# A change to a kernel

A Trainium2 kernel in Tile. Each change is traced through the code before it is run; then its result is given, and at the end why.

## The inputs

From the reference program:

~~~python
D_MODEL = 1024
BATCH = 1
SEQ = 1024
DEPTH = 1
DEC_BATCH = 1
DEC_SEQ = 32
PAST_LEN = 512
CHUNK = 64
Q_BLOCK = 128
PLE_DIM = 256
EPS = 1e-6
A_HEADS = D_MODEL // 128
A_DIM = 64
A_VDIM = 2 * A_DIM
R_HEADS = D_MODEL // 128
R_DK = 64
R_DV = 128
ROPE_BASE = 10000.0
D_FF = -(-8 * D_MODEL // (3 * 256)) * 256
IN_WIDTHS = (
    A_HEADS * 2 * A_DIM,
    A_HEADS * 2 * A_DIM,
    A_HEADS * A_VDIM,
    R_HEADS * R_DK,
    R_HEADS * R_DK,
    R_HEADS * R_DV,
    R_HEADS * R_DV,
    D_MODEL,
    D_MODEL,
)
IN_WIDTH = sum(IN_WIDTHS)
kernel_name = "diffattn_retention_gated_stream_step"
_drawn_inputs = setup_inputs
def setup_inputs(seed: int = 0) -> dict:
    key = jax.random.key(seed)
    ks = jax.random.split(key, 24)
    f32 = jnp.float32
    def nrm(k, shape, s):
        return jax.random.normal(k, shape, f32) * s
    def gain(k, shape):
        return 1.0 + 0.02 * jax.random.normal(k, shape, f32)
    return {
        "x_prompt": nrm(ks[0], (BATCH, SEQ, D_MODEL), 1.0),
        "x_sample": nrm(ks[1], (DEC_BATCH, DEC_SEQ, D_MODEL), 1.0),
        "cache_attn_k": nrm(ks[2], (DEPTH, DEC_BATCH, PAST_LEN, A_HEADS, 2 * A_DIM), 1.0),
        "cache_attn_v": nrm(ks[3], (DEPTH, DEC_BATCH, PAST_LEN, A_HEADS, A_VDIM), 1.0),
        "state_ret": nrm(ks[4], (DEPTH, DEC_BATCH, R_HEADS, R_DK, R_DV), 0.5),
        "p_prompt": nrm(ks[5], (DEPTH, BATCH, SEQ, PLE_DIM), 1.0),
        "p_sample": nrm(ks[6], (DEPTH, DEC_BATCH, DEC_SEQ, PLE_DIM), 1.0),
        "w_in": nrm(ks[7], (DEPTH, D_MODEL, IN_WIDTH), D_MODEL ** -0.5),
        "g_mix_norm": gain(ks[8], (DEPTH, D_MODEL)),
        "g_q_norm": gain(ks[9], (DEPTH, A_DIM)),
        "g_k_norm": gain(ks[10], (DEPTH, A_DIM)),
        "lam_q": nrm(ks[11], (DEPTH, 2, A_DIM), 0.1),
        "lam_k": nrm(ks[12], (DEPTH, 2, A_DIM), 0.1),
        "g_sub_norm": gain(ks[13], (DEPTH, A_VDIM)),
        "g_ret_norm": gain(ks[14], (DEPTH, R_HEADS, R_DV)),
        "w_o": nrm(ks[15], (DEPTH, D_MODEL, D_MODEL), D_MODEL ** -0.5),
        "g_ffn_norm": gain(ks[16], (DEPTH, D_MODEL)),
        "w_ff_gate": nrm(ks[17], (DEPTH, D_MODEL, D_FF), D_MODEL ** -0.5),
        "w_ff_up": nrm(ks[18], (DEPTH, D_MODEL, D_FF), D_MODEL ** -0.5),
        "w_ff_down": nrm(ks[19], (DEPTH, D_FF, D_MODEL), D_FF ** -0.5),
        "g_ple_norm": gain(ks[20], (DEPTH, D_MODEL)),
        "w_ple": nrm(ks[21], (DEPTH, PLE_DIM, D_MODEL), PLE_DIM ** -0.5),
        "w_ple_gate": nrm(ks[22], (DEPTH, D_MODEL, D_MODEL), D_MODEL ** -0.5),
    }
def setup_inputs(seed=0):
    import zlib
    import numpy as np
    out = dict(_drawn_inputs(seed))
    spreads = {}
    factors = {'g_q_norm': 6.523,
     'lam_k': 8.0,
     'g_sub_norm': 6.88,
     'g_ret_norm': 8.0,
     'g_ffn_norm': 4.478,
     'g_ple_norm': 8.0}
    for name, (base, spread) in spreads.items():
        noise = np.random.default_rng([zlib.crc32(name.encode()), seed]).standard_normal(out[name].shape)
        drawn = base * np.exp(spread * noise) if base else spread * noise
        out[name] = __import__('jax').numpy.asarray(drawn.astype(out[name].dtype))
    for name, factor in factors.items():
        out[name] = (out[name] * factor).astype(out[name].dtype)
    return out
~~~

## The kernel

This version passes the check below. Parts that the changes do not touch are left out, as marked.

~~~python
import math
from contextlib import ExitStack
import numpy as np
import concourse.bass as bass
import concourse.bass_isa as bass_isa
import concourse.tile as tile
from concourse import mybir
from concourse._compat import with_exitstack
F32 = mybir.dt.float32
F16 = mybir.dt.float16
BF16 = mybir.dt.bfloat16
I32 = mybir.dt.int32
AF = mybir.ActivationFunctionType
ALU = mybir.AluOpType
AX = mybir.AxisListType
PSUM = bass.MemoryType.PSUM
ABSMAX = bass_isa.ReduceOp.absmax
P = 128
D = 1024
KD = D // P
T = 1056
TP = 1024
TS = 32
NT = 9
H = 8
FF = 2816
NF = FF // P
PAST = 512
CH = 352
NCH = 3
NW = 4
WIDTH = (352, 352, 176, 176)
START = (0, 352, 704, 880)
NS = 13
EPS = 1e-6
LAM_INIT = 0.8 - 0.6 * math.exp(-0.3 * 0)
NEG = -3.0e38
LAG = 4
NQ = 6
FAR = 4
MARGIN = 0.3
def _f(x):
    return float(x)
LAT = 0.13
def V(n, f=1.0, x=0.0):
    return {"V": 0.07 + x + f * n / 960.0}
def S(n, x=0.0):
    return {"S": 0.1 + x + n / 1200.0}
def G(n, x=0.0):
    return {"G": 0.15 + x + 0.0021 * n}
def M(us):
    return {"M": us}
def DM(mb):
    return {"D": mb * 2.9}
def either(*ds):
    out = {}
    for d in ds:
        out.update(d)
    return out
class Flow:
    def __init__(self, buffers):
        self.free = {e: 0.0 for e in "MVSGD"}
        self.buffers = {k: [0.0] * n for k, n in buffers.items()}
        self.waiting = {k: [] for k in buffers}
        self.events, self.sleepers = {}, {}
        self.ready, self.n, self.now = [], 0, 0.0
    def add(self, gen, prio=0, at=None):
        self.n += 1
        self._step([gen, prio, self.n, self.now if at is None else at, None, False], None)
    def _step(self, c, value):
        while True:
# ... lines 72 to 86 left out
            if kind == "get":
                pool = self.buffers[key]
                if not pool:
                    self.waiting[key].append(c)
                    return
                t = min(pool)
                pool.remove(t)
                c[3] = max(c[3], t + LAT)
# ... lines 95 to 112 left out
            elif kind == "prio":
                c[1] = key
            elif kind == "delay":
                c[3] += key
            elif kind == "wait":
# ... lines 118 to 121 left out
    def run(self):
        while self.ready:
            best = None
            for c in self.ready:
                for e, us in c[4].items():
                    start = max(c[3], self.free[e])
                    k = (start + 0.0 if len(c[4]) == 1 else start + 0.3 * us, c[1], c[2])
                    if best is None or k < best[0]:
                        best = (k, c, e, start, us)
            _, c, e, start, us = best
            self.ready.remove(c)
            self.free[e] = start + us
            c[3] = start + us + (0.0 if e == "M" else LAT)
            self._step(c, e)
        assert not self.sleepers and not any(self.waiting.values())
def iter_later(key, us):
    yield ("delay", us)
    yield ("put", key)
def drain(gen):
    spec = next(gen, None)
    while spec is not None:
        try:
            spec = gen.send(next(iter(spec)) if isinstance(spec, dict) else None)
        except StopIteration:
            return
# ... lines 147 to 173 left out
):
    nc = tc.nc
    DT = tc.tile_pool
# ... lines 177 to 179 left out
    pw_d = dram.tile([KD, P, T], F32, name="pw_d")
    x1_d = dram.tile([KD, P, T], F32, name="x1_d")
    mix_d = dram.tile([H, P, 2, T], F16, name="mix_d")
    a_d = dram.tile([NF - NS, P, 2, T], F16, name="a_d")
    def sm(n, tag, bufs=2, dt=F32):
        return small.tile([P, n], dt, tag=tag, name=tag, bufs=bufs)
    def p2of(out, src, n, tag, norm=False):
        c = sm(n, tag + "c")
        yield V(n)
        nc.vector.tensor_scalar(out=c, in0=src, scalar1=1e-6 if tag == "gn" else 1e-36 if norm else 1e-18,
                                scalar2=1e36 if norm else 1e18, op0=ALU.max, op1=ALU.min)
        yield V(n)
        if norm:
            nc.vector.tensor_scalar(out=out.bitcast(I32), in0=c.bitcast(I32), scalar1=1, scalar2=0x7F800000,
                                    op0=ALU.logical_shift_right, op1=ALU.bitwise_and)
            return
        nc.vector.tensor_scalar(out=out.bitcast(I32), in0=c.bitcast(I32), scalar1=0x7F800000,
                                scalar2=None, op0=ALU.bitwise_and)
    cst_sb = const.tile([P, 3, P], F32, name="cst_sb")
    id32 = cst_sb[:, 0, :]
    cmask = cst_sb[:, 1, :]
    ones32 = cst_sb[:, 2, :]
    ones16 = ones32.bitcast(BF16).rearrange("p (c t) -> p c t", t=2)[:, :, 1]
    neghalf = const.tile([P, 4], F32, name="neghalf")
    nc.vector.memset(neghalf, -0.5)
    gcol_sb = const.tile([P, 3, KD], F32, name="gcol_sb")
    gS = const.tile([P, 3, KD], F32, name="gS")
    gd = const.tile([P, 3], F32, name="gd")
    mixun = const.tile([P, H], F32, name="mixun")
# ... lines 209 to 211 left out
    def stage():
        return stg.tile([P, 2 * T], F32, tag="st", name="st")
    def wtile():
        return wpool.tile([P, 3 * NF * P], F16, tag="w", name="w")
    def spread_max(amax, n, tag, at_bank=None):
        if at_bank is None:
            yield ("wait", "id")
        key, pool = at_bank or ("o", ps_o)
        yield ("get", key)
        yield M(0.1)
        pt = pool.tile([P, 512], F32, tag=key, name="mt")
        nc.tensor.transpose(out=pt[0:n, 0:P], in_=amax, identity=id32)
        yield V(P)
        mc = sm(1, tag + "mc")
# ... lines 226 to 228 left out
        else:
            yield V(n)
            row = sm(n, tag + "mr")[0:n]
            nc.vector.tensor_scalar(out=row, in0=id32[0:n, 0:n], scalar1=mc[0:n], scalar2=None, op0=ALU.mult)
        yield M(0.1)
        nc.tensor.matmul(out=pt[:, P:P + n], lhsT=ones32[0:n], rhs=row, start=True, stop=True)
        return pt[:, P:P + n]
    def weight_scale(amax, n, gi, tag, pool=True, norm=False, total=False, at_bank=None):
        p2 = sm(n, tag + "p2", 3)
        if total:
            if at_bank is None:
                yield ("wait", "id")
            key, psum = at_bank or ("o", ps_o)
            yield ("get", key)
            yield M(0.06)
            ps = psum.tile([P, 512], F32, tag=key, name="mt")[:, 0:1]
# ... lines 245 to 270 left out
    def weight_scale_now(amax, n, gi, tag):
        g = weight_scale(amax, n, gi, tag)
        try:
            while True:
                next(g)
        except StopIteration as e:
            return e.value
    pending = []
    def step():
        if pending:
            pending.pop(0)()
    def norm_steps(acc, dg, tag, split, late=0, W=CH):
        pending.extend([lambda: None] * late)
        B = W // 4
        box = []
        def first():
            ps = pss.tile([P, 512], F32, tag="ss", name="ss")
# ... lines 288 to 299 left out
        def second():
            ps, d = box
            nc.tensor.matmul(out=ps[:, 0:W], lhsT=ones32[0:B], rhs=d[0:B], start=True, stop=True)
            split(ps[:, 0:W])
        pending.extend((first, second))
    def split_x(g, xhi, xlo, xf, k, rs, gi):
        nc.vector.scalar_tensor_tensor(out=g, in0=xf, scalar=gS[:, gi, k:k + 1], in1=rs, op0=ALU.mult, op1=ALU.mult)
        nc.scalar.copy(xhi, g)
        eng = nc.gpsimd if k % 2 else nc.vector
        eng.tensor_tensor(out=xlo, in0=g, in1=xhi, op=ALU.subtract)
    def square_sum(pool, xf, k0, k1, acc, W=CH):
        for k in range(k0, k1):
            sq = acc if k == 0 else pool.tile([P, W], F32, tag="sq", name="sq")
            nc.scalar.activation(sq, xf(k), AF.Square)
            if k:
                nc.vector.tensor_tensor(out=acc, in0=acc, in1=sq, op=ALU.add)
    ENG = {"V": nc.vector, "S": nc.scalar, "G": nc.gpsimd}
    def copy(e, out, in_):
        (nc.scalar.copy if e == "S" else ENG[e].tensor_copy)(out, in_)
    at = [0]
    def load_block_steps(src, w, b, gi, tag, rowf, out, tail=False, due=None, late=None, hold=None):
        yield ("get", "st")
        st = stage()[:, 0:KD * 256].rearrange("p (k c) -> p k c", k=KD)
# ... lines 323 to 395 left out
    def mm3(ps, wh, wl, ah, al, first, last):
        nc.tensor.matmul(out=ps, lhsT=wh, rhs=ah, start=first, stop=False)
        nc.tensor.matmul(out=ps, lhsT=wh, rhs=al, start=False, stop=False)
        nc.tensor.matmul(out=ps, lhsT=wl, rhs=ah, start=False, stop=last)
    def pair_tile():
        return wtile()[:, 0:KD * 1024].rearrange("p (k a c) -> p k a c", k=KD, a=2), [None, None]
    def load_pair(srcs, gi, tag, rowf=None):
        w, d = pair_tile()
        for b in range(2):
            drain(load_block_steps(srcs[b], w, b, gi, tag, rowf, d, True))
        return w, d
    with ExitStack() as pa:
        xh = xh_pool.tile([P, KD, 2, T], F16, tag="xh", name="xh")
        ca = pa.enter_context(DT(name="ca", bufs=1))
        xs = ca.tile([P, KD, 2 * TS], F16, name="xs")
        id16 = ca.tile([P, P], F16, name="id16")
        mrow = ca.tile([P, P], BF16, name="mrow")
        nc.vector.memset(mrow, 0.0)
        nc.vector.memset(mrow[0:1, 0:64], 1.0)
        mneg = ca.tile([P, 64], BF16, name="mneg")
        nc.vector.memset(mneg, 0.0)
        nc.vector.memset(mneg[0:1], NEG)
        dec_sb = ca.tile([P, H, 2], F32, name="dec_sb")
        gqk = ca.tile([P, 2, P], F32, name="gqk")
        qkp2 = ca.tile([P, 2], F32, name="qkp2")
        scs = ca.tile([P, 1], F32, name="scs")
        kun = ca.tile([P, 1], F32, name="kun")
        kbound = ca.tile([P, 1], F32, name="kbound")
        lam = ca.tile([P, 1], F32, name="lam")
        nlam = ca.tile([P, 1], F32, name="nlam")
        lsc = ca.tile([P, 1], F32, name="lsc")
        lun = ca.tile([P, 1], F32, name="lun")
        gsub = ca.tile([P, P], F32, name="gsub")
        mb_a = ca.tile([P, 1], F32, name="mb_a")
        hp = pa.enter_context(DT(name="hp", bufs=1))
        wk = pa.enter_context(DT(name="wk", bufs=2))
# ... lines 432 to 434 left out
        ps_o = pa.enter_context(DT(name="ps_o", bufs=3, space=PSUM))
        cs_sb = hp.tile([P, NT, 2, 32], F32, name="cs_sb")
        kT = hp.tile([P, 4, T], F16, name="kT")
        vh = hp.tile([P, NT, 2, P], F16, name="vh")
        oa = hp.tile([P, NQ, P], F32, name="oa")
        qk = hp.tile([P, NQ, P], F32, name="qk")
        qz = [hp.tile([P, P], F32, name="qz%d" % j) for j in range(2)]
        for j in range(2):
            nc.gpsimd.memset(qz[j][64:128], 0.0)
        S2 = hp.tile([P, 2, P], F32, name="S2")
        nc.gpsimd.memset(S2[64:128], 0.0)
        s02 = hp.tile([P, 2, P], F32, name="s02")
        suz = hp.tile([P, 4, P], F32, name="suz")
# ... lines 448 to 452 left out
        gsc = ca.tile([P, 3], F32, name="gsc")
# ... lines 454 to 470 left out
        def const_c():
            yield DM(0.2)
            nc.sync.dma_start(out=cst_sb, in_=cst)
            yield ("delay", 2.0)
            yield ("set", "id")
            yield ("wait", ("x", 0))
            yield V(P)
            nc.vector.tensor_copy(id16, id32)
        def const_g():
# ... lines 480 to 483 left out
            for j in range(2):
# ... lines 485 to 487 left out
                pt = ps_o.tile([P, 512], F32, tag="o", name="t")
# ... lines 489 to 493 left out
        def const_b():
# ... lines 495 to 497 left out
            rows_sb = wk.tile([P, 3, P], F32, tag="th", name="th").rearrange("p a c -> p (a c)")
            lam_sb = wk.tile([P, 2, P], F32, tag="z", name="z", bufs=3)
# ... lines 500 to 565 left out
        def norm_x(i):
            R = P if i < NT - 1 else TS
# ... lines 568 to 583 left out
            sq = pp_.tile([P, 1024], F32, tag="p", name="xsq")
# ... lines 585 to 599 left out
            for b in range(2):
                yield ("get", "o")
                yield M(0.45)
                pt = ps_o.tile([P, 512], F32, tag="o", name="t").rearrange("p (b c) -> p b c", b=4)[:, :, 0:R]
                for k in range(4):
                    nc.tensor.transpose(out=pt[:, k], in_=xf[0:R, (4 * b + k) * P:(4 * b + k + 1) * P], identity=id32[0:R, 0:R])
                if b:
                    yield ("put", "xc")
                    xdone.append(i)
                    if len(xdone) == NT:
                        yield ("put", "w")
                ks = slice(4 * b, 4 * b + 4)
                hi, lo = [xh[:, ks, a, i * P:i * P + P] if i < NT - 1 else xs[:, ks, a * TS:(a + 1) * TS] for a in range(2)]
                g = yield either(S(4 * R), V(4 * R))
                copy(g, hi, pt)
                yield V(4 * R)
                nc.vector.tensor_tensor(out=lo, in0=pt, in1=hi, op=ALU.subtract)
                yield ("put", "o")
            yield ("set", ("x", i))
        def project(w, ps, i, s):
# ... lines 620 to 631 left out
            for g in range(4):
                yield M(0.44)
                gs = slice(g * P, g * P + P)
                c0 = g * 2 * TS
                for k in range(KD):
                    last = k == KD - 1
                    for a in (1, 0) if last else (0, 1):
                        nc.tensor.matmul(out=ps[:, c0:c0 + (2 - a) * TS], lhsT=w[:, k, a, gs], rhs=xs[:, k, 0:(2 - a) * TS],
                                         start=(k == 0 and a == 0), stop=(last and a == 0))
        def fold(i, ps):
# ... lines 642 to 645 left out
            su = wk.tile([P, 4, TS], F32, tag="su", name="su", bufs=1)
            psv = ps[:, 0:8 * TS].rearrange("p (g a c) -> p g a c", g=4, a=2)
            nc.scalar.copy(su, psv[:, :, 1])
            yield V(P)
            nc.vector.tensor_tensor(out=suz[:, :, 0:TS], in0=psv[:, :, 0], in1=su, op=ALU.add)
            yield M(0.5)
            for g in range(4):
                nc.tensor.transpose(out=ps[:, g * P:g * P + P], in_=suz[:, g], identity=id32)
            yield ("put", "su")
            return ps, "pj"
        def rms_small(ss, R, n, tag):
            yield G(0, 0.5 + 0.2 * n)
            r = sm(n, tag + "r", 6)
            nc.gpsimd.tensor_scalar(out=ss[0:R], in0=ss[0:R], scalar1=EPS, scalar2=None, op0=ALU.add)
            nc.gpsimd.tensor_tensor(out=r[0:R], in0=ss[0:R], in1=neghalf[0:R, 0:n], op=ALU.pow)
            return r
        def prep_head_a(h, w, e):
# ... lines 663 to 670 left out
            gr = hp.tile([P, P], F32, tag="grn", name="grn", bufs=2)
# ... lines 672 to 679 left out
        def cache_steps(h, dA, e):
# ... lines 681 to 686 left out
            nc.sync.dma_start(out=vc, in_=cv[h])
            yield ("delay", 6.0)
            am = sm(2, "cam")
            due = h * NT + NT - 1
            yield ("get", "p")
            sq = pp_.tile([P, 1024], F32, tag="p", name="csq").bitcast(BF16)
            for m, (n, src) in enumerate(((1024, st[:, 0:1024]), (512, st[:, 1024:1536]))):
                yield ("prio", 2 if due - at[0] > FAR else -2)
                yield S(n, 0.24)
                nc.scalar.activation(sq[:, 0:n], src, AF.Square, accum_out=am[:, m:m + 1])
            yield ("put", "p")
            yield ("get", "o")
            yield M(0.06)
            pt = ps_o.tile([P, 512], F32, tag="o", name="mt")[:, 0:2]
# ... lines 701 to 729 left out
            kcs = hp.tile([P, 4, PAST], F16, tag="kcs", name="kcs")
            vcs = hp.tile([P, 4, 2, P], F16, tag="vcs", name="vcs")
            for m in range(2):
                yield ("prio", 2 if due - at[0] > FAR else -2)
                yield S(512, 0.08)
                nc.scalar.activation(kcs[:, m], kc[:, m], AF.Copy, scale=s[:, 0:1])
                yield V(512, 1.0, 0.06)
                nc.vector.scalar_tensor_tensor(out=kcs[:, 2 + m], in0=kc[:, m], scalar=s[:, 0:1], in1=kcs[:, m],
                                               op0=ALU.mult, op1=ALU.subtract)
            yield S(512, 0.08)
            nc.scalar.activation(vcs[:, :, 0], vc, AF.Copy, scale=s[:, 1:2])
            yield V(512, 1.0, 0.06)
            nc.vector.scalar_tensor_tensor(out=vcs[:, :, 1], in0=vc, scalar=s[:, 1:2], in1=vcs[:, :, 0],
                                           op0=ALU.mult, op1=ALU.subtract)
            e.update(kcs=kcs, vcs=vcs, sc=sc, kre=kre, do_s=do_s, vsc=vsc)
            yield ("put", "st")
            yield ("set", ("cache", h))
        def attend(key, i, R, q4, sblocks, masked, vblocks, NK, sc_ap, do_ap):
            pm, Z = [], sm(2, "Z", 6)
            nm = sm(2, "nm", 6)
            nb = sm(2, "nb", 6)
            for ms in ((0, 1),) if NK <= 512 else ((0,), (1,)):
                yield ("get", "sc")
                yield M(len(ms) * (2 * NK / 2400.0 + 0.03))
                ps = ps_s.tile([P, 1024], F32, tag="sc", name="sc")
                for m in ms:
# ... lines 756 to 761 left out
                if m:
                    yield ("put", "q4")
                    yield ("set", ("s",) + key)
                yield V(NK * len(ms))
                mc = slice(ms[0], m + 1)
                pv = ps[0:R, 0:512 * len(ms)].rearrange("p (m c) -> p m c", m=len(ms))[:, :, 0:NK] if NK <= 512 else ps[0:R, 0:NK]
                nc.vector.tensor_reduce(out=nm[0:R, mc], in_=pv, axis=AX.X, op=ALU.max, negate=True)
                g = yield either(V(1, 1.0, 0.06), G(1, 0.2))
                ENG[g].tensor_scalar(out=nb[0:R, mc], in0=nm[0:R, mc], scalar1=sc_ap[0:R], scalar2=None, op0=ALU.mult)
                for m in ms:
                    yield ("get", "p")
                    yield S(NK, 0.14)
                    pt = pp_.tile([P, 1024], F32, tag="p", name="p")
                    if NK % P and not m:
                        nc.gpsimd.memset(pt[:, NK:NK + P - NK % P], 0.0)
                    p0 = 512 * ms.index(m)
                    nc.scalar.activation(pt[0:R, 0:NK], ps[0:R, p0:p0 + NK], AF.Exp, bias=nb[0:R, m:m + 1], scale=sc_ap[0:R],
                                         accum_out=Z[0:R, m:m + 1])
                    pm.append(pt)
                yield ("put", "sc")
            yield V(2)
            rz = sm(2, "rz", 6)
            nc.vector.reciprocal(rz[0:R], Z[0:R])
            yield V(1, 1.0, 0.06)
            cz = sm(1, "cz", 6)
            nc.vector.scalar_tensor_tensor(out=cz[0:R], in0=rz[0:R, 1:2], scalar=nlam[0:R], in1=Z[0:R, 0:1],
                                           op0=ALU.mult, op1=ALU.mult)
            p0, p1 = pm[0][0:R, 0:NK], pm[1][0:R, 0:NK]
            yield V(NK, 1.0, 0.06)
            nc.vector.scalar_tensor_tensor(out=p0, in0=p1, scalar=cz[0:R], in1=p0, op0=ALU.mult, op1=ALU.add)
            yield ("put", "p")
            yield V(1)
            dz = sm(1, "dz", 6)
            nc.vector.tensor_tensor(out=dz[0:R], in0=rz[0:R, 0:1], in1=do_ap[0:R], op=ALU.mult)
            nb_ = len(vblocks)
            yield ("get", "aT")
            aT = wk.tile([P, 2, 8, P], F16, tag="aT", name="aT")
            for j0 in range(0, nb_, 4):
                js = range(j0, min(j0 + 4, nb_))
                yield ("get", "o")
                yield M(0.107 * len(js))
                pt = ps_o.tile([P, 512], F32, tag="o", name="t").rearrange("p (b c) -> p b c", b=4)
                for j in js:
                    n = vblocks[j][0]
                    nc.tensor.transpose(out=pt[0:n, j - j0, 0:R], in_=pm[0][0:R, j * P:j * P + n], identity=id32[0:R, 0:R])
                if js[-1] == nb_ - 1:
                    yield ("put", "p")
                n, nj = vblocks[js[-1]][0], len(js)
                hi = aT[0:n, 0, j0:j0 + nj, 0:R]
                g = yield either(S(nj * R, 0.05), V(nj * R, 1.0, 0.06))
                if g == "S":
                    nc.scalar.activation(hi, pt[0:n, 0:nj, 0:R], AF.Copy, scale=lsc[0:n])
                else:
                    nc.vector.tensor_scalar(out=hi, in0=pt[0:n, 0:nj, 0:R], scalar1=lsc[0:n], scalar2=None, op0=ALU.mult)
                yield V(nj * R, 1.0, 0.06)
                nc.vector.scalar_tensor_tensor(out=aT[0:n, 1, j0:j0 + nj, 0:R], in0=pt[0:n, 0:nj, 0:R], scalar=lsc[0:n], in1=hi,
                                               op0=ALU.mult, op1=ALU.subtract)
                yield ("put", "o")
            yield ("get", "o")
            yield M(0.165 * nb_)
            po = ps_o.tile([P, 512], F32, tag="o", name="po")[0:R, 0:P]
            for j in range(nb_):
                n, v_hi, v_lo = vblocks[j]
                nc.tensor.matmul(out=po, lhsT=aT[0:n, 0, j, 0:R], rhs=v_hi, start=(j == 0), stop=False)
                nc.tensor.matmul(out=po, lhsT=aT[0:n, 0, j, 0:R], rhs=v_lo, start=False, stop=False)
            for j in range(nb_):
                n, v_hi, v_lo = vblocks[j]
                nc.tensor.matmul(out=po, lhsT=aT[0:n, 1, j, 0:R], rhs=v_hi, start=False, stop=(j == nb_ - 1))
            yield ("put", "aT")
            yield ("set", ("av",) + key)
            u = key[0] * NT + i
# ... lines 833 to 836 left out
            of = wk.tile([P, P], F32, tag="of", name="of")
            nc.scalar.activation(of[0:R], po, AF.Copy, scale=dz[0:R])
            yield ("put", "o")
            yield S(P, 0.0)
            sq = wk.tile([P, P], F32, tag="sqj", name="sqj", bufs=1)
            ss = sm(1, "oss", 6)
            nc.scalar.activation(sq[0:R], of[0:R], AF.Square, scale=_f(P ** -0.5), accum_out=ss[0:R])
            r = yield from rms_small(ss, R, 1, "oa")
            yield V(P, 1.0, 0.06)
# ... lines 846 to 848 left out
        def rotary(h, i, R, zr):
# ... lines 850 to 853 left out
            ta = wk.tile([P, 2, 2, 32], F32, tag="ta", name="ta")
# ... lines 855 to 857 left out
            tb = wk.tile([P, 2, 2, 32], F32, tag="tb", name="tb")
            sinb = cs_sb[0:R, i, 1].unsqueeze(1).unsqueeze(1).broadcast_to([R, 2, 2, 32])
            nc.gpsimd.tensor_tensor(out=tb[0:R], in0=zrv[0:R], in1=sinb, op=ALU.mult)
            yield G(64)
            nc.gpsimd.tensor_tensor(out=qkv[0:R, :, 0], in0=ta[0:R, :, 0], in1=tb[0:R, :, 1], op=ALU.subtract)
            yield G(64)
            nc.gpsimd.tensor_tensor(out=qkv[0:R, :, 1], in0=ta[0:R, :, 1], in1=tb[0:R, :, 0], op=ALU.add)
        def values(h, i, R, ps, kv, zr, dA, e, buf, key):
            yield ("prio", -1)
            t0 = i * P
            yield S(P, 0.05)
            nc.scalar.activation(kv[0:R, 1], ps[0:R, 256:384], AF.Copy, scale=dA[1][0:R])
            if h and i < NT - 1:
                yield ("wait", ("av", h - 1, NT - 2))
            vs_ = _f(2.0 ** -20) if i < NT - 1 else e["vsc"][0:R]
            yield S(P)
            nc.scalar.activation(vh[0:R, i, 0], ps[0:R, 256:384], AF.Copy, scale=vs_)
            for b in range(2):
                yield S(64, 0.05)
                nc.scalar.activation(zr[0:R, 64 - 64 * b:128 - 64 * b], ps[0:R, 384 + 64 * b:448 + 64 * b], AF.Copy,
                                     scale=e["ddec"][0:R, b:b + 1])
            yield V(P)
            nc.vector.scalar_tensor_tensor(out=vh[0:R, i, 1], in0=ps[0:R, 256:384], scalar=vs_, in1=vh[0:R, i, 0],
                                           op0=ALU.mult, op1=ALU.subtract)
            yield ("put", buf)
            yield ("prio", 1)
# ... lines 884 to 887 left out
        def unit_a(h, i, ps, dA, e):
            R, RT = P, P if i < NT - 1 else TS
# ... lines 890 to 897 left out
            z = wk.tile([P, 2, P], F32, tag="z", name="z", bufs=3)
            nc.scalar.activation(z[0:R], ps[0:R, 0:256], AF.Copy, scale=dA[0][0:R])
            yield ("get", "kv")
            kv = wk.tile([P, 2, P], F32, tag="kv", name="kv", bufs=3)
# ... lines 902 to 904 left out
            zr = wk.tile([P, P], F32, tag="zr", name="zr")
# ... lines 906 to 910 left out
            sq = wk.tile([P, 4, 64], F32, tag="sqz", name="sqz")
            nc.scalar.activation(sq[0:R], zg[0:R], AF.Square, scale=0.125)
            yield V(256)
            ss = sm(4, "qss", 6)
            nc.vector.tensor_reduce(out=ss[0:R], in_=sq[0:R], axis=AX.X, op=ALU.add)
            yield ("put", "sqz")
            r = yield from rms_small(ss, R, 4, "qk")
            g = yield either(G(256), V(256))
            ENG[g].tensor_tensor(out=zg[0:R], in0=zg[0:R], in1=r[0:R].unsqueeze(2).broadcast_to([R, 4, 64]), op=ALU.mult)
            g = yield either(G(256), V(256))
            ENG[g].tensor_tensor(out=z[0:R], in0=z[0:R], in1=gqk[0:R], op=ALU.mult)
            yield ("wait", ("v", h, i))
            yield G(128)
            nc.gpsimd.tensor_tensor(out=kv[0:R, 0], in0=z[0:R, 1], in1=kun[0:R].broadcast_to([R, P]), op=ALU.mult)
            nc.sync.dma_start(out=kvo[h, t0:t0 + RT], in_=kv[0:RT])
            yield ("later", ("kv", 3.0))
            if i == NT - 1:
# ... lines 928 to 931 left out
            st = wk.tile([P, 6, 2, 64], F16, tag="qst", name="qst")
# ... lines 933 to 936 left out
            yield V(384, 1.0, 0.07)
            nc.vector.tensor_tensor(out=sf[:, 1:3], in0=zqk[:, 0], in1=sf[:, 0:4:3], op=ALU.subtract)
            nc.vector.tensor_tensor(out=st[0:R, 4:6], in0=zqk[:, 1].unsqueeze(2).broadcast_to([R, 2, 2, 64]),
                                    in1=st[0:R, 2:4], op=ALU.subtract)
            yield ("put", "z")
            yield ("get", "o")
            yield M(0.336)
            pt = ps_o.tile([P, 1024], F16, tag="o", name="t")
            ptv = pt[:, 0:768].rearrange("p (g c) -> p g c", g=6)
            for g in range(6):
                nc.tensor.transpose(out=ptv[:, g, 0:R], in_=st[0:R, g].rearrange("p a c -> p (a c)"), identity=id16[0:R, 0:R])
            yield ("put", "qst")
            if h and i < NT - 1:
                yield ("wait", ("s", h - 1, NT - 2))
            g = yield either(V(512, 0.5), S(512, -0.09))
            copy(g, kT[:, :, t0:t0 + RT], ptv[:, 2:6, 0:RT])
            yield ("get", "q4")
            g = yield either(V(256, 0.5), S(256, -0.07))
            q4 = wk.tile([P, 2, P], F16, tag="q4", name="q4")
            copy(g, q4[:, :, 0:R], ptv[:, 0:2, 0:R])
            yield ("put", "o")
            if i < NT - 1:
# ... lines 959 to 961 left out
                NK = t0 + P
                sblocks = [(b0, min(512, NK - b0), kT[:, :, b0:min(b0 + 512, NK)]) for b0 in range(0, NK, 512)]
                yield from attend((h, i), i, R, q4, sblocks, True, [(P, vh[:, j, 0], vh[:, j, 1]) for j in range(i + 1)],
                                  NK, scs, e["do_p"])
            else:
                sblocks = [(0, PAST, e["kcs"]), (PAST, TS, kT[:, :, t0:t0 + TS])]
                vblocks = [(P, e["vcs"][:, j, 0], e["vcs"][:, j, 1]) for j in range(4)]
                vblocks.append((P, vh[:, i, 0], vh[:, i, 1]))
                yield from attend((h, i), i, R, q4, sblocks, False, vblocks, PAST + TS, e["sc"], e["do_s"])
            yield ("put", "A")
            yield ("set", ("oa", h, i))
# ... lines 973 to 1006 left out
        def retention(h, i, R, vr, e, box):
# ... lines 1008 to 1010 left out
            pr = ps_o.tile([P, 512], F32, tag="o", name="pr")
# ... lines 1012 to 1016 left out
            qT = wk.tile([P, P], F32, tag="qT", name="qT")
# ... lines 1018 to 1023 left out
            por = ps_o.tile([P, 512], F32, tag="o", name="por")[0:R, 0:P]
# ... lines 1025 to 1029 left out
            inn = wk.tile([P, P], F32, tag="inn", name="inn")
# ... lines 1031 to 1050 left out
        def unit_b(h, i, ps, dB, e):
            R, RT = P, P if i < NT - 1 else TS
# ... lines 1053 to 1059 left out
            vr = wk.tile([P, P], F32, tag="vr", name="vr")
# ... lines 1061 to 1063 left out
            th = wk.tile([P, 3, P], F32, tag="th", name="th")
# ... lines 1065 to 1069 left out
            gu = wk.tile([P, P], F32, tag="gu", name="gu")
# ... lines 1071 to 1079 left out
            sq = wk.tile([P, P], F32, tag="sqj", name="sqj", bufs=1)
# ... lines 1081 to 1084 left out
            of = wk.tile([P, P], F32, tag="orf", name="orf", bufs=3)
# ... lines 1086 to 1093 left out
            mx = wk.tile([P, P], F32, tag="mx", name="mx", bufs=3)
# ... lines 1095 to 1102 left out
            pt = ps_o.tile([P, 512], F32, tag="o", name="t")
# ... lines 1104 to 1107 left out
            mt = hp.tile([P, 2, P], F16, tag="mixT", name="mixT", bufs=4)
# ... lines 1109 to 1118 left out
            def steps(b0, b1):
                if b0 == 0:
                    yield ("get", "w")
                    res.extend(pair_tile())
                    yield ("set", ("wt", ab, h))
                yield ("wait", ("wt", ab, h))
                for b in range(b0, b1):
                    yield from load_block_steps(win[h, 2 * ab + b], res[0], b, 0, "wAB"[1 + ab], None, res[1],
                                                due=h * NT + ab * (LAG if h else 9))
                    yield ("set", ("w", ab, h, b))
# ... lines 1129 to 1134 left out
        def load_wo_0():
            yield ("get", "w")
            yield ("wait", "mixun")
            w, d = pair_tile()
            tail["wos"][0] = w, d
            for j in range(2):
                yield from load_block_steps(wo[j], w, j, None, "o", mixun, d)
            yield ("set", "wo0")
# ... lines 1143 to 1145 left out
            def late():
                if j == 0:
                    yield ("get", "w")
                    tail["wos"][1] = pair_tile()
                    yield ("set", "wo1")
                yield ("wait", "wo1")
                tail["wos"][1][1][j] = d[j]
                return tail["wos"][1][0]
# ... lines 1154 to 1191 left out
        def ple(part):
            yield ("wait", "ple")
            pp16, wp16, pd = tail["ple"]
            for m in (2 * part,):
                for pair in (((m, 0), (m, 1)), ((m + 1, 0), (m + 1, 1)), ((m, 2), (m + 1, 2))):
                    for n, (j, c) in enumerate(pair):
                        yield ("get", "pj")
                        yield M(0.89)
                        pp = ps_j.tile([P, 512], F32, tag="pj", name="pj")[:, 0:CH]
# ... lines 1201 to 1206 left out
                        if n == 0:
                            pws = pp_.tile([P, 1024], F32, tag="p", name="pws")[:, 0:2 * CH].rearrange("p (a t) -> p a t", a=2)
# ... lines 1209 to 1219 left out
        def last_mix():
            for i in range(NT):
                yield ("wait", ("b", H - 1, i))
            nc.sync.dma_start(out=tail["mixs"][:, H - 1], in_=mix_d[H - 1])
        def stream():
# ... lines 1225 to 1233 left out
            for s in range(NT * H + LAG):
                at[0] = s
                h, i = divmod(s, NT)
                if h < H:
# ... lines 1238 to 1265 left out
                    ps = ps_j.tile([P, 512], F32, tag="pj", name="pj")
# ... lines 1267 to 1271 left out
                if s >= LAG:
# ... lines 1273 to 1278 left out
                    ps = ps_j.tile([P, 512], F32, tag="pj", name="pj")
                    yield from project(wBs[h][0], ps, i, s)
                    if (h, i) == (H - 1, NT - 1):
                        tail["mixs"] = xh_pool.tile([P, KD, 2, T], F16, tag="xh", name="mixs")
# ... lines 1283 to 1299 left out
    def bank():
        return psb.tile([P, 512], F32, tag="ps", name="ps")[:, 0:CH]
    rf = const.tile([P, NF], F32, name="rf")
    HK = KD // 2
    A1, A2, A4, S1, S2, S3, S4 = range(7)
    T2, T3, T4 = range(3)
    with ExitStack() as pc:
        ap = pc.enter_context(DT(name="ap0", bufs=1))
        rows_a = [ap.tile([P, 2, T], F16, name="a%d" % j) for j in range(2)]
        def a_row(j):
            return rows_a[j if j < NS else j - NS]
        back, halves = [], {}
        def down_mm(ps, wt, js, c, first=True, last=True):
            cs = slice(c * CH, (c + 1) * CH)
            for j in js:
                a = back[j] if j < NF - NS else a_row(j)
                nc.tensor.matmul(out=ps, lhsT=wt[:, 0, j], rhs=a[:, 0, cs], start=(first and j == js[0]), stop=False)
                nc.tensor.matmul(out=ps, lhsT=wt[:, 1, j], rhs=a[:, 0, cs], start=False, stop=False)
                nc.tensor.matmul(out=ps, lhsT=wt[:, 2, j], rhs=a[:, 1, cs], start=False, stop=(last and j == js[-1]))
                if j == 5:
                    step()
        with ExitStack() as pw:
            tp = pw.enter_context(DT(name="tp", bufs=1, side="right"))
            tT = [tp.tile([P, 3, HK, 2, WIDTH[2 * p]], F16, name="tT%d" % p) for p in range(2)]
# ... lines 1324 to 1329 left out
            def span(c):
                return slice(START[c], START[c] + WIDTH[c])
            def bank_w(c):
                return psb.tile([P, 512], F32, tag="ps", name="ps")[:, 0:WIDTH[c]]
            def either_tt(n, out, in0, in1, op):
                g = yield either(V(n), G(n))
                ENG[g].tensor_tensor(out=out, in0=in0, in1=in1, op=op)
            ROWS = (1, 2)
            def parts16(key, out, src):
                p, name, k = key
                n, CW = ROWS[p], WIDTH[2 * p]
                yield S(n * CW, 0.05)
                nc.scalar.copy(out[0], src)
                yield from either_tt(n * CW, out[1], src, out[0], ALU.subtract)
                for j in range(n):
                    yield ("set", ("o", p, name, k + j))
            def sums(c, k):
                p, CW = c // 2, WIDTH[c]
                n = ROWS[p]
                W = n * CW
# ... lines 1350 to 1353 left out
                def row(ks):
                    return xh1[:, ks, 0, cs], xh1[:, ks, 1, cs]
                def tr(i):
                    return t[:, i, lo, 0], t[:, i, lo, 1]
# ... lines 1358 to 1379 left out
            def residual(c):
                p, odd = divmod(c, 2)
                CW = WIDTH[c]
                cs = span(c)
                xf = xc.tile([P, KD, CW], F32, tag="xf%d" % p, name="xf", bufs=2)
# ... lines 1385 to 1388 left out
                acc = wkb.tile([P, CH], F32, tag="acc", name="acc")[:, 0:n * CW]
                for m in range(KD):
# ... lines 1391 to 1401 left out
                    sq = wkb.tile([P, CH], F32, tag="sq", name="sq")[:, 0:n * CW] if m >= n else acc
# ... lines 1403 to 1410 left out
                B = CW // 4
                ps = pss.tile([P, 512], F32, tag="ss", name="ss")
# ... lines 1413 to 1423 left out
                dg = wkb.tile([P, CH], F32, tag="dg", name="dg")[:, 0:CW]
# ... lines 1425 to 1443 left out
                yield ("put", "ss")
            def split(j, w, s, i, src):
                yield S(HK * P, 0.18)
                nc.scalar.activation(w[:, i, 0], src, AF.Copy, scale=s)
                yield ("delay", 0.4)
                yield V(HK * P, 1.0, 0.06)
                nc.vector.scalar_tensor_tensor(out=w[:, i, 1], in0=src, scalar=s, in1=w[:, i, 0], op0=ALU.mult, op1=ALU.subtract)
                yield ("set", ("gw", j, i))
            def comb_w(out, in0, in1, op):
                yield G(HK * P, 0.1)
                nc.gpsimd.tensor_tensor(out=out, in0=in0, in1=in1, op=op)
                yield ("delay", 0.6)
# ... lines 1456 to 1537 left out
            def gu_out(key, j, cs, pg, pu):
# ... lines 1539 to 1541 left out
                th = tp.tile([P, CH], F32, tag="th", name="th", bufs=2)[:, 0:CW]
# ... lines 1543 to 1555 left out
            def gu_sums(j, p):
                ca, cb = span(2 * p), span(2 * p + 1)
                CW = WIDTH[2 * p]
                def sn(tag):
                    return tp.tile([P, CH], F32, tag=tag, name=tag, bufs=2)[:, 0:CW]
                def product(n):
                    yield ("wait", ("pp", j, p, n))
                    yield ("delay", 0.25)
                    return banks[j, p, n]
                def comb(out, in0, ps, op=ALU.add):
                    yield V(CW, 1.0, 0.06)
                    nc.vector.tensor_tensor(out=out, in0=in0, in1=ps, op=op)
# ... lines 1568 to 1624 left out
            def stream_bc():
# ... lines 1626 to 1649 left out
                for j, p in [(0, 0), (1, 0), (0, 1), (1, 1)] + [(j, p) for j in range(2, NF) for p in range(2)]:
# ... lines 1651 to 1655 left out
                    if (j, p) == (2, 0):
                        pb.close()
                        ap = pc.enter_context(DT(name="ap1", bufs=1))
                        rows_a.extend(ap.tile([P, 2, T], F16, name="a%d" % n) for n in range(2, NS))
# ... lines 1660 to 1682 left out
        wk = pc.enter_context(DT(name="wkC", bufs=2))
        back.extend(ap.tile([P, 2, T], F16, name="b%d" % j) for j in range(NF - NS))
        x2 = xh_pool.tile([P, KD, T], F32, tag="xh", name="x2")
# ... lines 1686 to 1689 left out
        def down_out(ps, d, m, c):
            cs = slice(c * CH, (c + 1) * CH)
            nc.vector.scalar_tensor_tensor(out=x2[:, m, cs], in0=ps, scalar=d, in1=x2[:, m, cs], op0=ALU.mult, op1=ALU.add)
# ... lines 1693 to 1712 left out
        def norm2_sum(pool, c):
            acc = pool.tile([P, CH], F32, tag="acc", name="acc", bufs=1)
            square_sum(pool, lambda k: x2[:, k, c * CH:(c + 1) * CH], 0, KD, acc)
            return acc
        def norm2(pool, acc, xt, c):
            def split(rs):
                for k in range(KD):
                    split_x(pool.tile([P, CH], F32, tag="sq", name="sx"), xt[k // 4][:, k % 4, 0], xt[k // 4][:, k % 4, 1],
                            x2[:, k, c * CH:(c + 1) * CH], k, rs, 2)
            norm_steps(acc, lambda: pool.tile([P, CH], F32, tag="sq", name="dg"), "ne", split)
        def parts(t):
            return t.rearrange("p (k a c) -> p k a c", k=4, a=2)
# ... lines 1725 to 1749 left out
    with ExitStack() as pe:
        wb = pe.enter_context(DT(name="wbE", bufs=1))
        wk = pe.enter_context(DT(name="wkE", bufs=2))
        xts = [xt0] + [[parts(wb.tile([P, 8 * CH], F16, name="xh2_%d%d" % (c, j))) for j in range(2)] for c in (1, 2)]
        for c in range(NCH):
            cs = slice(c * CH, (c + 1) * CH)
            pws = wk.tile([P, KD, CH], F32, tag="pws", name="pws")
# ... lines 1757 to 1759 left out
            for m in range(KD):
# ... lines 1761 to 1765 left out
                for j in range(n):
# ... lines 1767 to 1773 left out
                    th = wk.tile([P, CH], F32, tag="th", name="th")[:, js]
                    nc.scalar.activation(th, ps, AF.Tanh, scale=hdp[:, m // 2:m // 2 + 1])
                    nc.vector.scalar_tensor_tensor(out=th, in0=th, scalar=1.0, in1=pws[:, m, js], op0=ALU.add, op1=ALU.mult)
                    yo = wk.tile([P, CH], F32, tag="yo", name="yo", bufs=3)[:, js]
# ... lines 1778 to 1809 left out
    def col(b, h, n):
        return w[:, :, b + n * h:b + n * h + n]
# ... lines 1812 to 1817 left out
    def cols(m, n):
        k = m.shape[0] // P
        return m.reshape(k, P, m.shape[1] // n, n).transpose(2, 1, 0, 3)
# ... lines 1821 to 1840 left out
_OUTS = [("yT", (KD, P, T)), ("kvo", (H, T, 2, P)), ("ro", (2, H, 64, P))]
def _assemble(yT, kvo, ro):
    y = yT.reshape(D, T).T
    kv = kvo.transpose(2, 1, 0, 3)
    c = np.ascontiguousarray
    return (c(y[:TP])[None], c(y[TP:])[None],
            c(kv[0, :TP])[None, None], c(kv[1, :TP])[None, None], c(ro[0])[None, None],
            c(kv[0, TP:])[None, None], c(kv[1, TP:])[None, None], c(ro[1])[None, None])
def kernel(**inputs):
# ... lines 1850 to 1855 left out
    for name, a in _layout(inputs).items():
        arrays[f"in_{name}_dram"] = a
        args.append(nc.dram_tensor(f"in_{name}_dram", a.shape, _mybir.dt.from_np(a.dtype), kind="ExternalInput").ap())
    for i, (_, shape) in enumerate(_OUTS):
        args.append(nc.dram_tensor(f"out_{i}_dram", shape, _mybir.dt.float32, kind="ExternalOutput").ap())
# ... lines 1861 to 1865 left out
~~~

## The check

Each version is built for the chip and then run in the instruction-level simulator with its race detector on. The run must end, and the outputs must be finite and agree with the reference within bounds. A version can fail by a data race, a semaphore race, a deadlock, NaN or inf, wrong values, a read of memory that it has not written, or a refusal by the build. The simulator fills memory that was never written with NaN and refuses most reads of bytes that still belong to an earlier tile. Tile gives a tile its slot at its first write; tiles of one tag take their slots in the order in which the code first writes them, while other ready work may be reordered; a deadlock over slots is found when the kernel is built.

## Change 1, to the kernel above

~~~diff
--- before.py
+++ after.py
@@ -52,6 +52,12 @@
     return {"M": us}
 def DM(mb):
     return {"D": mb * 2.9}
+def X(us):
+    return {"D": us}
+def xbar(tiles):
+    return 0.5 + 0.027 * tiles
+def landed(tiles):
+    return ("delay", 2.0 + 0.03 * tiles)
 def either(*ds):
     out = {}
     for d in ds:
@@ -789,34 +795,28 @@
             p0, p1 = pm[0][0:R, 0:NK], pm[1][0:R, 0:NK]
             yield V(NK, 1.0, 0.06)
             nc.vector.scalar_tensor_tensor(out=p0, in0=p1, scalar=cz[0:R], in1=p0, op0=ALU.mult, op1=ALU.add)
-            yield ("put", "p")
             yield V(1)
             dz = sm(1, "dz", 6)
             nc.vector.tensor_tensor(out=dz[0:R], in0=rz[0:R, 0:1], in1=do_ap[0:R], op=ALU.mult)
             nb_ = len(vblocks)
+            NB = nb_ * P
+            pf = pm[1].bitcast(F16)
+            hi, lo, src = pf[0:R, 0:NB], pf[0:R, NB:2 * NB], pm[0][0:R, 0:NB]
+            g = yield either(S(NB, 0.05), V(NB, 1.0, 0.06))
+            if g == "S":
+                nc.scalar.activation(hi, src, AF.Copy, scale=lsc[0:R])
+            else:
+                nc.vector.tensor_scalar(out=hi, in0=src, scalar1=lsc[0:R], scalar2=None, op0=ALU.mult)
+            yield V(NB, 1.0, 0.06)
+            nc.vector.scalar_tensor_tensor(out=lo, in0=src, scalar=lsc[0:R], in1=hi, op0=ALU.mult, op1=ALU.subtract)
+            yield ("put", "p")
             yield ("get", "aT")
-            aT = wk.tile([P, 2, 8, P], F16, tag="aT", name="aT")
-            for j0 in range(0, nb_, 4):
-                js = range(j0, min(j0 + 4, nb_))
-                yield ("get", "o")
-                yield M(0.107 * len(js))
-                pt = ps_o.tile([P, 512], F32, tag="o", name="t").rearrange("p (b c) -> p b c", b=4)
-                for j in js:
-                    n = vblocks[j][0]
-                    nc.tensor.transpose(out=pt[0:n, j - j0, 0:R], in_=pm[0][0:R, j * P:j * P + n], identity=id32[0:R, 0:R])
-                if js[-1] == nb_ - 1:
-                    yield ("put", "p")
-                n, nj = vblocks[js[-1]][0], len(js)
-                hi = aT[0:n, 0, j0:j0 + nj, 0:R]
-                g = yield either(S(nj * R, 0.05), V(nj * R, 1.0, 0.06))
-                if g == "S":
-                    nc.scalar.activation(hi, pt[0:n, 0:nj, 0:R], AF.Copy, scale=lsc[0:n])
-                else:
-                    nc.vector.tensor_scalar(out=hi, in0=pt[0:n, 0:nj, 0:R], scalar1=lsc[0:n], scalar2=None, op0=ALU.mult)
-                yield V(nj * R, 1.0, 0.06)
-                nc.vector.scalar_tensor_tensor(out=aT[0:n, 1, j0:j0 + nj, 0:R], in0=pt[0:n, 0:nj, 0:R], scalar=lsc[0:n], in1=hi,
-                                               op0=ALU.mult, op1=ALU.subtract)
-                yield ("put", "o")
+            RT = P if i < NT - 1 else TS
+            aT = wk.tile([P, 2 * 8 * P], F16, tag="aT", name="aT")[:, 0:2 * NB].rearrange("p (a j c) -> p a j c", a=2, c=P)
+            yield X(xbar(2 * nb_ * RT // 16))
+            nc.sync.dma_start_transpose(out=aT.rearrange("p a j c -> p (a j) c")[:, :, 0:RT], in_=pf[0:RT, 0:2 * NB])
+            yield landed(2 * nb_ * RT // 16)
+            yield ("put", "p")
             yield ("get", "o")
             yield M(0.165 * nb_)
             po = ps_o.tile([P, 512], F32, tag="o", name="po")[0:R, 0:P]
~~~

### Trace

1. The diff, in its order.
 - Hunk 1 adds `X`, `xbar` and `landed`, which produce scheduling costs only. `X` yields a cost on key `"D"`.
 - Hunk 2, in `attend`, first moves the two `("put", "p")` tokens.
 - It then adds `pf = pm[1].bitcast(F16)` and the slices `hi`, `lo` and `src`, with one scale copy and one subtract over `NB = nb_ * P` columns (tag "p").
 - It removes the loop of PE transposes through `ps_o` tag "o" and their two evacuations into `aT`.
 - It reshapes `aT` from [P, 2, 8, P] to [P, 2048] F16, cut to 2*NB and viewed as (a, j, c). Tag "aT" and its bytes (4096 per partition) stay the same.
 - It adds `dma_start_transpose` on `nc.sync` from `pf[0:RT, 0:2 * NB]` into `aT`, with `RT` 128 or 32.

2. The helpers. `Flow.free` is built over "MVSGD", so key `"D"` exists, and `("delay", ...)` is a handled kind. `M` and `DM` have the same form as `X`. These affect emission order and which engine is picked for an `either`.

3. Size of `pf`. A "p" tile is [P, 1024] F32, so 2048 halves after the bitcast; `csq` uses the same kind of bitcast with 1024 BF16 columns. Prompt block i=0 has nb_=1 and NB=128, with hi in 0:128 and lo in 128:256. Block i=3 has NB=512, lo in 512:1024. Block i=7 has NB=1024, lo in 1024:2048, which fills the tile exactly. The sample block has 5 vblocks, so NB=640 and lo in 640:1280. All are in bounds.

4. Is `pm[1]` still needed when hi overwrites it? Its last reader as probabilities is `scalar_tensor_tensor(out=p0, in0=p1, ... in1=p0 ...)`, written earlier on the Vector engine. When hi runs on ScalarE this is a cross-engine write after read on one tile, and Tile tracks it from tile accesses. The operation that writes lo reads `src` in `pm[0]` and hi in `pm[1]` columns 0:NB and writes NB:2*NB, so no operand overlaps its output.

5. Is `src` fully written? Prompt: NK = t0 + 128 = NB, all from Exp and the combination. Sample: NK = 544, NB = 640; `if NK % P and not m` memsets columns 544:640 of the m=0 tile, which is `pm[0]`. Columns 0:544 come from Exp. `src` has no hole, and hi and lo are therefore complete on R rows.

6. Scale operand. `lsc[0:R]` replaces `lsc[0:n]`. The old form applied `lsc` on key partitions and the new one applies it on query partitions, so they agree only if `lsc` is uniform across partitions. Its writer is left out. The old use multiplied every key block by the same column, with one later factor `dz` per query undoing it, so a scale that varied over partitions could not have been undone after the sum over keys. The column is uniform in the passing version.

7. Legality of the transpose. The issuer is SP, so HWDGE; the element is 2 bytes; RT is 128 or 32, multiples of 16; the destination is SBUF at steps of 256 bytes. The Trainium skill's DMA page asks for exactly these: HWDGE, SBUF destination, 2-byte dtype, partition dimension in sixteens, 32-byte alignment. It also warns that two transposing streams corrupt each other; the printed lines transpose only from `nc.sync`. The 3-D destination maps in[r, b*128+c] to out[c, b, r], with 2*nb_ blocks of 128 matching 2*NB columns. Whether the builder takes this 3-D form the Trainium skill does not say.

8. Tokens and slots. Formerly one "p" token came back after the combination and one after the last PE transpose. Now one returns after lo, when `pm[0]` is finished, and one after the DMA, when `pm[1]` is finished. Two gets meet two puts. While the generator waits for "aT" it holds one "p" token, as before; between the combination and lo it holds two but performs no get. No new cycle of tokens appears. Removing the "o" gets with their matching puts leaves that count balanced as well.

9. What does the DMA write in `aT`, and what do the matmuls read? Writer: `out=aT.rearrange("p a j c -> p (a j) c")[:, :, 0:RT]`. Reader, unchanged: `lhsT=aT[0:n, 0, j, 0:R]` and `lhsT=aT[0:n, 1, j, 0:R]`. For prompt blocks RT = 128, so the two agree if R is 128.

10. Value of R at the sample block. `unit_a` has `R, RT = P, P if i < NT - 1 else TS`. Python binds the conditional to the second element alone, so R = 128 for every i and RT = 32 at i = 8. `attend` is then called with `R` as its third argument. Could an unseen line rebind R to 32? The printed ones around it speak against that: `copy(g, kT[:, :, t0:t0 + RT], ptv[:, 2:6, 0:RT])` needs a separate RT, the sample's vblock `(P, vh[:, i, 0], vh[:, i, 1])` reads all 128 rows that `values` fills as `vh[0:R, i, 0]`, and `fold` transposes `suz` in 128 columns.

11. So at h=0, i=8: the DMA writes columns 0:32 of each of 10 blocks. The first matmul, j=0, n=128, reads `aT[0:128, 0, 0, 0:128]`; columns 32:128 have no writer in this tile. In the old code both evacuations wrote `0:R`, all 128 columns, and no memset of `aT` replaces that.

12. What lies in those bytes? `wk` has bufs=2 and "aT" sets no other count. Nine units run per head, so the sample's tile is the ninth and reuses a slot that prompt blocks filled: the bytes at columns 32:128 belong to an earlier `aT` tile. Their values would only reach output rows 32:128, discarded by RT slices such as `kv[0:RT]`, so numbers might survive; but the simulator refuses the read itself. The read does not depend on schedule.

13. Remaining places. `po` is [0:R, 0:P], still 128 rows, so the matmul shape does not hide the read. The j loops run to nb_=5, and blocks 5..9 of the flattened index are the lo half, in agreement with `aT[0:n, 1, j]`.

14. Weighing. Step 11 is certain on each schedule at the first sample block of head 0; prompt blocks before it look sound. A build refusal of the 3-D transpose would come sooner but has no supporting line. The forecast is a refused read of another tile's bytes in `aT` columns 32:128.

Verdict before the run: it reads memory that it has not written, or goes out of bounds (chance of passing: 8 in 100).

### Result

The version read memory that it had not written, or went out of bounds.

~~~text
RuntimeError: Attempt to read data for sbuf tensor aT_2217 (id: 444) accessed memory that's potentially conflicting with
  - aT_1989 (line 815, id: 400)
~~~

## Trying a fix

Steps 9 to 12 already found it: the refused read of `aT_2217` is the matmuls' read of columns 32:128 at the sample block, and `aT_1989`, made at line 815, is an earlier `aT`. The transpose must fill all `R` columns; `pf` has those rows.

~~~diff
--- before.py
+++ after.py
@@ -815,5 +815,5 @@
             aT = wk.tile([P, 2 * 8 * P], F16, tag="aT", name="aT")[:, 0:2 * NB].rearrange("p (a j c) -> p a j c", a=2, c=P)
             yield X(xbar(2 * nb_ * RT // 16))
-            nc.sync.dma_start_transpose(out=aT.rearrange("p a j c -> p (a j) c")[:, :, 0:RT], in_=pf[0:RT, 0:2 * NB])
+            nc.sync.dma_start_transpose(out=aT.rearrange("p a j c -> p (a j) c")[:, :, 0:R], in_=pf[0:R, 0:2 * NB])
             yield landed(2 * nb_ * RT // 16)
             yield ("put", "p")
~~~

With `R` 128 the DMA writes every column that the matmuls read, from rows of `hi` and `lo` that are written in full. The sample then takes the same form as the prompt blocks, with ten blocks of 128; tiles, tokens and scheduling costs stay as built. What remains is a fault behind the first, such as a race around the transposes or an `lsc` that differs over partitions; neither looks likely. Chance of passing: 85 in 100.

The patched version passed the check.

The run confirms that the refused read is gone and that nothing else stopped the check; the patched version was not run on a chip. The patch cures the fault: every column that the matmuls read now has a writer. It gives up the shorter transpose of the sample block, 32 rows instead of 128. `xbar` and `landed` still count `RT` there, 20 tiles where `R` gives 80; these are scheduling estimates only.

## Why change 1 failed

The deciding rule comes from the check: most reads of bytes that still belong to an earlier tile are refused, the reads of `aT` by these matmuls among them, whatever becomes of the values.

A chip would probably give right outputs. Column c of `lhsT` reaches only output row c, and the stale bytes hold finite halves of an earlier block; the final use of `of` is left out. No chip run was made.

The trace in hindsight. The forecast was right, and steps 9 to 11 decided it. In step 12 the example `kv[0:RT]` is wrong: that slice stores keys and values and discards no row of `po`. Step 10 inferred that no left-out line rebinds `R`, and step 6 that `lsc` is uniform; the refused read agrees with the first, and the patched version, which keeps `scale=lsc[0:R]` and passes, agrees with the second. The doubt in step 7, whether the builder takes the 3-D destination, is settled: the failing version was built and ran to this read, and the patched version keeps that form.

To carry over. When a DMA transpose replaces a PE transpose and its evacuation, compare the columns it writes with those the following matmul reads in the short last block, using the value each of `R` and `RT` really holds there.
